# A change to a kernel

A Trainium2 kernel in raw Bass. Each change is traced through the code before it is run; then its result is given, and at the end why.

## The inputs

From the reference program:

~~~python
D_MODEL = 2048
BATCH = 1
SEQ = 256
DEPTH = 2
N_EVEN = (DEPTH + 1) // 2
N_ODD = DEPTH // 2
N_MEM = 256
RMS_EPS = 1e-6
D_FF = 4 * D_MODEL
DN_HEADS = 8
DN_HEAD_DIM = 128
DN_WIDTH = DN_HEADS * DN_HEAD_DIM
DN_CONV = 3
DN_CHUNK = 64
SC_WIDTH = D_MODEL - DN_WIDTH
SC_CONV = 3
EV_IN = 4 * DN_WIDTH + 4 * DN_HEADS + 3 * SC_WIDTH
EV_OUT = DN_WIDTH + SC_WIDTH
DSA_PATTERNS = ((128, 1), (512, 4), (2048, 16))
DSA_GROUPS = len(DSA_PATTERNS)
DSA_HEADS_PER_GROUP = 4
DSA_HEAD_DIM = 128
DSA_HEADS = DSA_GROUPS * DSA_HEADS_PER_GROUP
DSA_QKV = DSA_HEADS * DSA_HEAD_DIM
DSA_OUT = DSA_HEADS_PER_GROUP * DSA_HEAD_DIM
REL_BUCKETS = 32
REL_MAX_DIST = 1024
NEG_INF = -1e30
RW_HEADS = 8
RW_HEAD_DIM = 64
RW_WIDTH = RW_HEADS * RW_HEAD_DIM
RW_DECAY_LORA = 64
RW_AAA_LORA = 64
RW_GATE_LORA = 128
RW_SPLITS = (RW_WIDTH, RW_WIDTH, RW_WIDTH, RW_DECAY_LORA, RW_DECAY_LORA, RW_AAA_LORA, RW_AAA_LORA, RW_GATE_LORA)
RW_IN = sum(RW_SPLITS)
RW_GN_EPS = 64e-5
XA_HEADS = 4
~~~

The reference program's inputs, by name, type and shape:

~~~text
x: float32 [1, 256, 2048]
mem: float32 [1, 256, 2048]
rel_bias: float32 [32, 12]
norm_mix: float32 [2, 2048]
norm_xattn: float32 [2, 2048]
norm_mem: float32 [2, 2048]
norm_ffn: float32 [2, 2048]
xa_wq: float32 [2, 2048, 512]
xa_wk: float32 [2, 2048, 512]
xa_wv: float32 [2, 2048, 512]
xa_wo: float32 [2, 512, 2048]
xa_qn: float32 [2, 128]
xa_kn: float32 [2, 128]
ffn_w1: float32 [2, 2048, 8192]
ffn_w2: float32 [2, 8192, 2048]
ev_w_in: float32 [1, 2048, 7200]
ev_w_out: float32 [1, 2048, 2048]
dn_conv: float32 [1, 3072, 3]
dn_a_log: float32 [1, 2, 8]
dn_dt_bias: float32 [1, 2, 8]
dn_norm: float32 [1, 128]
sc_conv: float32 [1, 1024, 3]
od_w_in: float32 [1, 2048, 6528]
od_w_out: float32 [1, 1024, 2048]
ca_qn: float32 [1, 128]
ca_kn: float32 [1, 128]
rw_mu: float32 [1, 1920]
rw_w0: float32 [1, 2, 512]
rw_w2: float32 [1, 2, 64, 512]
rw_a0: float32 [1, 2, 512]
rw_a2: float32 [1, 2, 64, 512]
rw_g2: float32 [1, 128, 512]
rw_k_k: float32 [1, 512]
rw_k_a: float32 [1, 512]
rw_r_k: float32 [1, 8, 64]
rw_ln_w: float32 [1, 512]
rw_ln_b: float32 [1, 512]
~~~

## The kernel

This version passes the check below. Parts that the changes do not touch are left out, as marked.

~~~python
from contextlib import ExitStack
import concourse.bass as bass
from concourse import mybir
P = 128
D = 2048
S = 256
NT = S // P
KD = D // P
RAW = 4
SPLIT = 4
AHEAD = SPLIT
UNIT = 1024
# ... lines 13 to 35 left out
RW_F = RW_W // P
# ... lines 37 to 88 left out
def build(nc, x_in, mem_in, stream, small, wide, masks, bias_table, rel_bias, bias_line, bias_rows, x_out):
# ... lines 90 to 94 left out
    with ctx:
# ... lines 96 to 150 left out
        def R(at, *shape):
# ... lines 152 to 166 left out
        s_dve, s_act, s_pool = sem("s_dve"), sem("s_act"), sem("s_pool")
# ... lines 168 to 213 left out
        s_rc, s_rF, s_rRA, s_rbk, s_rM, s_rMAT, s_rbt, s_rBK, s_rz1, s_rz1s = (
            sem(n) for n in ("s_rc", "s_rF", "s_rRA", "s_rbk", "s_rM", "s_rMAT", "s_rbt", "s_rBK", "s_rz1", "s_rz1s"))
# ... lines 216 to 221 left out
        squares = W(8192, NT, D)
# ... lines 223 to 278 left out
        class Gemm:
# ... lines 280 to 296 left out
            def row_part(self, c, lhsT, first, last, k_tiles=KD, k_ready=None, after_unit=None, by_token=False):
                g = self.chunk0 + c
                acc = self.banks(c) if first == 0 else bank[2 * (g % 2):2 * (g % 2) + 2]
                for n in range(first, last):
# ... lines 301 to 306 left out
                    if (k % 2, t, j) == (0, 0, 0) or n == first:
# ... lines 308 to 409 left out
        def act_norm(act, name, hT_free, between=None):
# ... lines 411 to 413 left out
            nc.scalar.activation(squares[:, 0, :], x[:, 0, :], ACT.Square, accum_out=ss[:, 0:1]).then_inc(s_sq, 1)
# ... lines 415 to 417 left out
            if between:
                between()
            for b in range(8):
                act_hi_half(act, name, b, hT_hi)
        def dve_norm(dve, name, hT_free, between=None):
# ... lines 423 to 425 left out
            dve_step(nc.vector.tensor_tensor_reduce(out=squares[:, 1, :], in0=x[:, 1, :], in1=x[:, 1, :], scale=1.0,
# ... lines 427 to 435 left out
            if between:
                between()
# ... lines 438 to 837 left out
        def split_in_turn(write, eng, l, c, turn, last, which=range(8)):
# ... lines 839 to 905 left out
                            m = nc.vector.tensor_tensor(half, half, wide_bank(starts[name][0] + c, i)[:, 0:S], ADD)
                            if i % 2:
                                m.then_inc(taken, 1)
                        dve.wait_ge(s_uh, turn * 4 + (4 * FF_TURNS * l + c + 1))
                        nc.vector.tensor_tensor(u_lo[:, 4 * c:4 * c + 4, :].rearrange("p k s -> p (k s)"), usq[:, c],
                                                f32(u_hi[:, 4 * c:4 * c + 4, :].rearrange("p k s -> p (k s)")), SUB).then_inc(s_u, 1)
                        continue
                    banks, taken = chunk_banks(name, c)
                    halved = last and (l, c) == (1, 7)
                    if not halved:
                        dve.wait_ge(s_used, turn * FF_UNITS + chunk_done(name, c))
                    for t in range(NT):
                        if halved and t == 0:
                            dve.wait_ge(s_end, 1)
                        elif halved:
                            dve.wait_ge(s_used, turn * FF_UNITS + chunk_done(name, c))
                        cols = x[:, t, (c - 4) * 512:(c - 3) * 512]
                        nc.vector.scalar_tensor_tensor(out=cols, in0=banks[t][:, :], scalar=linv[:, t:t + 1], in1=cols,
                                                       op0=MULT, op1=ADD).then_inc(taken, 1)
            run_turns(dve, l, one_turn)
            next_lo[0] += FF_TURNS * FF_UNITS
            if l == 0:
                for b in range(6, 8):
                    dve_lo_half(dve, "mix1", b, hT_hi, hT_lo)
        SMALL, MASKS, HALF = 5, LEVELS - 1, P // 2
        HALVES = [slice(0, HALF), slice(HALF, P)]
        SIDES = [(HALVES[0], HALVES[1]), (HALVES[1], HALVES[0])]
        def side_of(ap, level, right):
            size = 1 << level
            if len(ap.shape) == 3:
                return ap.rearrange("p m (n two s) -> p m n two s", two=2, s=size)[:, :, :, int(right)]
            return ap.rearrange("p (n two s) -> p n two s", two=2, s=size)[:, :, int(right)]
        def level_mask(d, level):
            i = C["level"].start + (d * MASKS + level) * HALF
            return const[:, i:i + HALF].unsqueeze(1).broadcast_to([P, 4, HALF])
        def nth(group, level, d, first=0, count=LEVELS):
            return (group * count + level - first) * 2 + d + 1
        def iv_p_of(group, level, d):
            return nth(group, level, d, 1, LEVELS - 1)
        def act_inv_diag(act, group, AT, d):
            if group:
                act.wait_ge(iv_mt[d], group * MASKS)
            for rows in HALVES:
                m = nc.scalar.activation(iv_diag[rows, d], AT[rows, :, rows], ACT.Copy)
            m.then_inc(iv_a, 1)
        def pool_inv_mask(pool, group, views, level, d):
            MT = views[3]
            n = group * MASKS + level
            if n >= len(MT):
                before, its_level = divmod(n - len(MT), MASKS)
                pool.wait_ge(iv_p if its_level else iv_t,
                             iv_p_of(before, its_level, d) if its_level else nth(before, 0, d))
            if level == 0:
                pool.wait_ge(iv_a, 2 * group + d + 1)
            nc.gpsimd.tensor_tensor(MT[n % len(MT)][:, d], iv_diag[:, d], level_mask(d, level), MULT).then_inc(iv_mt[d], 1)
        def pe_inv_level(pe, group, views, AT, level, between):
            T, Tt, Pm, MT, _ = views
            for d in range(2):
                pe.wait_ge(iv_t, nth(group, level - 1, d))
                if level < MASKS:
                    pe.wait_ge(iv_mt[d], group * MASKS + level + 1)
                    mask = MT[(group * MASKS + level) % len(MT)]
                    for m in range(4):
                        for rows in HALVES:
                            i = nc.tensor.matmul(aux[d][rows, m * HALF:(m + 1) * HALF], lhsT=mask[rows, d, m, :],
                                                 rhs=T[rows, d, m, :], start=True, stop=True)
                else:
                    left, right = SIDES[d]
                    for m in range(4):
# ... lines 975 to 981 stand in the diff
                if level == MASKS:
                    left, right = SIDES[d]
                    for m in range(4):
# ... lines 985 to 990 stand in the diff
                    for j in range(2 if level == SMALL else 1):
                        for rows in HALVES:
                            lhsT, rhs = ((Tt[rows, d, m, :], side_of(Pm[rows, d, m], level, d == 1)),
                                         (Pm[rows, d, m, :], side_of(Tt[rows, d, m], level, d == 0)))[j]
                            at = (4 * j + m) * 32
# ... lines 996 to 1002 stand in the diff
                pe.wait_ge(s_rMAT, 4)
            if group == 0:
                pe.wait_ge(s_D, 2)
                pe.wait_ge(s_eg, 2)
            for level in range(1, LEVELS):
                pe_inv_level(pe, group, views, AT, level, between)
        def act_inv(act, group, views, between):
            _, Tt, Pm, _, Tf = views
            for level in range(1, LEVELS):
                for d in range(2):
                    act.wait_ge(iv_p, iv_p_of(group, level, d))
                    if iv_p_of(group, level, d) > 2:
                        act.wait_ge(iv_q, iv_p_of(group, level, d) - 2)
# ... lines 1016 to 1028 stand in the diff
            if group >= 2 and d == 0:
                dve.wait_ge(iv_f, group - 1)
            dve.wait_ge(iv_mt[d], group * MASKS + 1)
            eye = const[:, C["eye"]].unsqueeze(1).broadcast_to([P, 4, HALF])
            nc.vector.tensor_tensor(Tt[:, d], eye, MT[group * MASKS % len(MT)][:, d], SUB).then_inc(iv_tt, 1)
            dve.wait_ge(iv_tt, nth(group, 0, d, 0, SMALL))
            nc.vector.transpose(flat(T[:, d]), flat(Tt[:, d])).then_inc(iv_t, 1)
        def dve_inv(dve, group, views, between):
            T, Tt, Pm, MT, Tf = views
            flat = lambda v: v.rearrange("p m s -> p (m s)")
            for level in range(1, LEVELS):
                for d in range(2):
                    dve.wait_ge(iv_q, iv_p_of(group, level, d))
                    if level == MASKS:
                        left, right = SIDES[d]
                        nc.vector.tensor_scalar(Tf[left, d, :, right],
                                                aux[d][left, 2 * P:2 * P + 4 * HALF].rearrange("p (m n) -> p m n", n=HALF),
                                                -1.0, None, MULT).then_inc(iv_t, 1)
                        between(2 * level - 2 + d)
                        continue
                    for j, (dst, right) in enumerate(((T, d == 1), (Tt, d == 0))[:2 if level == SMALL else 1]):
                        v = side_of(dst[:, d], level, right)
                        got = aux[d][:, (2 + j) * P:(3 + j) * P].rearrange("p (m n s) -> p m n s", m=4, s=1 << level)
                        i = nc.vector.tensor_tensor(v, v, got, SUB)
                    i.then_inc(iv_t, 1)
                    if level < SMALL:
                        dve.wait_ge(iv_t, nth(group, level, d))
                        nc.vector.transpose(flat(Tt[:, d]), flat(T[:, d])).then_inc(iv_tt, 1)
                    between(2 * level - 2 + d)
        def pool_clear(Tf):
            return nc.gpsimd.memset(Tf, 0.0)
        dn_qT, dn_kT = W(0, DN_H, S), W(2048, DN_H, S)
        dn_k, dn_v = W(4096, NT, DN_W), W(6144, NT, DN_W)
        gate = W(8192, NT, DN_W)
        yscT = W(10240, 8, S)
        G = 12288
        stage = [W(G + 1032 * i, 4, S + 2) for i in range(2)]
        conv = [W(G + 2064 + 1024 * i, 4, S) for i in range(2)]
        cgate = W(G + 4112, 4, S)
        abT = W(17408, S)[0:32]
        dn_vT = W(6144, DN_H, S)
        sc_conv = W(G + 2048, 4, S)
        q_sq, k_sq = M(2048, NT, DN_H, P), M(0, NT, DN_H, P)
        dn_AT = [M(3072, 2, 4, P), W(G, 2, 4, P)]
        dn_Tt = [R(1024, 2, 4, P), W(G + 2048, 2, 4, P)]
        QKT = [M(2048, 2, 4, P), H(0, 2, 4, P)]
        Dm = M(0, 2, 4, P)
        qTg = [H(1024, 2, 2, P), H(1536, 2, 2, P)]
        eg = W(G + 3584, 2, 2, P)
        vb1, vb2, kd1, vn1, vn2, S1 = (H(2560 + 512 * i, 2, 2, P) for i in range(6))
        dn_inv = [(V(at, 2, 4, HALF), V(at + 512, 2, 4, HALF), W(G + 3072, 2, 4, HALF),
                   [W(G + 4096 + 512 * i, 2, 4, HALF) for i in range(4)] + [H(6144 + 512 * i, 2, 4, HALF) for i in range(2)], Tt)
                  for V, at, Tt in ((W, G + 1024, dn_Tt[0]), (H, 7168, dn_Tt[1]))]
        o_tok = W(6144, NT, DN_H, P)
        o_sq = H(5632, NT, 2, P)
        y_tok = W(G + 2048, NT, DN_H, P)
        def stat(at, n=32):
            return st[:, 128 + at:128 + at + n].rearrange("p (t n) -> p t n", t=NT)
        abv, beta, xb, ax, soft, decay_g = stat(0, 64), stat(64), stat(96), stat(128), stat(160), stat(192)
        ea = st[:, 128 + 224:128 + 240]
        cum, ecum = stat(240, 64), stat(304, 64)
        dn_ms, dn_sd, dn_rn = stat(368), stat(400), stat(432)
        rq = stat(464, 16)
        abk, nec, ncum = stat(480), stat(512), stat(544)
        kds = stat(0)
        o_ss, o_ms, o_sd, o_r = (st[:, 128 + 576 + 16 * i:128 + 592 + 16 * i] for i in range(4))
        FIRST = (0, 1)
        N_SC = 6
        decay_rows = W(17664, NT, 8, 16)
        def conv_w(name, tile, tap):
# ... lines 1099 to 1111 left out
        def pe_even(pe):
# ... lines 1113 to 1118 left out
                nc.tensor.matmul(out, lhsT=ab_hi[:, cols], rhs=hT_hi[:, k, :], start=k == 0, stop=False)
                nc.tensor.matmul(out, lhsT=ab_hi[:, cols], rhs=hT_lo[:, k, :], start=False, stop=False)
                m = nc.tensor.matmul(out, lhsT=ab_lo[:, cols], rhs=hT_hi[:, k, :], start=False, stop=k == KD - 1)
            m.then_inc(s_ab, 1)
            def turn_gates(u):
                if u == 3:
                    pe.wait_ge(s_abv, 1)
                    for t in range(NT):
                        m = nc.tensor.transpose(aux[1][:, 32 * t:32 * t + 32], abT[:, t * P:(t + 1) * P], ident[0:32, 0:32])
                    m.then_inc(s_ab, 1)
            qkv.column_chunk(1)
            qkv.column_chunk(2, after_unit=turn_gates)
            for c in range(3, 6):
                qkv.column_chunk(c)
            for c in range(2):
                Gemm(pe, "ev_gate").row_chunk(c, hT_tile, after_unit=lambda u, c=c: pe_delta_head(pe, c - 2, u))
            for c in range(N_SC):
                Gemm(pe, "ev_sc").column_chunk(c, after_unit=lambda u, c=c: pe_delta_head(pe, c, u))
            ev_out = Gemm(pe, "ev_out")
            def row_tile(k, t):
                return hT_tile((SC_TILE + DN_TILE)[k], t)
            def early_rows(first, last):
                ev_out.row_part(0, row_tile, first, last, k_ready=lambda k: pe.wait_ge(s_yT, SC_READY[k]))
            for hp in range(DN_GROUPS):
                def between(slot):
                    for step in range(5):
                        if hp and slot == DN_PE["tail"][step]:
                            pe_delta_tail(pe, hp - 1, step)
                    for d in range(2):
                        for piece in PIECES[d]:
                            if hp + 1 < DN_GROUPS and slot == DN_PE[piece][d]:
                                pe_delta_pre(pe, hp + 1, d, piece)
                    if slot == 20 or (slot == 23 and hp + 1 < DN_GROUPS):
                        pe.wait_ge(s_D, min(2 * hp + 4, 2 * DN_GROUPS))
                        pe_fill(bank[7], 4 if slot == 20 else 5)
                    elif slot == 23:
                        pe.wait_ge(s_os, DN_GROUPS - 1)
                        early_rows(0, 6)
                pe_inv(pe, hp, dn_inv[hp % 2], [dn_AT[hp % 2][:, d] for d in range(2)], between)
            for step in range(5):
                pe_delta_tail(pe, DN_GROUPS - 1, step)
                if step < 4:
                    early_rows(6 + EARLY_ROWS[step], 6 + EARLY_ROWS[step + 1])
            def turn_heads(u):
                if u > 1:
                    return
                pe.wait_ge(s_y, u + 1)
                for b in range(2 * u, 2 * u + 2):
                    for i in range(2):
                        for t in range(NT):
                            m = nc.tensor.transpose(aux[b][:, (2 * i + t) * P:(2 * i + t + 1) * P],
                                                    y_tok[:, t, 2 * b + i, :], ident)
                    m.then_inc(s_yt, 1)
            def first_chunks(out):
                half = KD // 2 * NT * 3
                early_rows(24, half)
                pe.wait_ge(s_os, DN_GROUPS)
                out.row_part(1, row_tile, 0, half, after_unit=turn_heads)
                out.row_part(0, row_tile, half, 2 * half, k_ready=lambda k: pe.wait_ge(s_yT, 5 + (k - KD // 2) // 2))
                out.row_part(1, row_tile, half, 2 * half)
                return 2
            pe_out_cross(pe, 0, "ev_out", KD, row_tile, first_chunks)
        EARLY_ROWS = (0, 4, 8, 14, 18)
        SC_READY = (1, 2, 2, 3, 3, 4, 4, 4)
        SC_TILE, DN_TILE = (4, 12, 13, 14, 15, 5, 6, 7), (0, 1, 2, 3, 8, 9, 10, 11)
        DN_GROUPS = 4
        OUT_BANK = (0, 0, 0, 2)
        def tail_bank(hp, n):
            return bank[n + (6 if hp + 1 == DN_GROUPS else 0)]
# ... lines 1188 to 1194 stand in the diff
            return {"cum": bank[cum_bank], "mask": bank[cum_bank + 1], "kk": bank[pair], "kq": bank[pair + 1]}
        def pe_delta_head(pe, c, u):
            if (c, u) == (-1, 0):
                pe.wait_ge(s_silu, 6)
                pe.wait_ge(s_abv, 2)
                pe_delta_turn(pe, dn_vT, 0)
            elif (c, u) == (0, 1):
                pe_delta_turn(pe, dn_kT, 4)
            elif (c, u) == (1, 1):
                pe_delta_turn(pe, dn_qT, 8)
            elif (c, u) == (2, 1):
                pe.wait_ge(s_g, 1)
                pe.wait_ge(s_kv_a, 12)
                for t in range(NT):
                    for kind, masks_ in enumerate(((1, 3), (2, 0))):
                        for d in range(2):
                            at = t * 32 + kind * 16 + 8 * d
                            m = nc.tensor.matmul(aux[1][:, at:at + 8], lhsT=const_of("causal", masks_[d]),
                                                 rhs=decay_g[:, t, 8 * d:8 * d + 8], start=True, stop=True)
                m.then_inc(s_head_pe, 1)
                for d in range(2):
                    for t in range(NT):
                        m = nc.tensor.matmul(aux[2][:, (2 * d + t) * P:(2 * d + t + 1) * P], lhsT=eightfold(decay_rows, t),
                                             rhs=const_of("causal", 2 * d + 1), start=True, stop=True)
                m.then_inc(s_head_pe, 1)
            elif (c, u) == (3, 1):
                pe.wait_ge(s_head_act, 1)
                for d in range(2):
                    for piece in ("cum", "mask"):
                        pe_delta_pre(pe, 0, d, piece)
            elif (c, u) == (4, 1):
                for piece in ("kk", "kq"):
                    pe_delta_pre(pe, 0, 0, piece)
        def pe_delta_turn(pe, src, before):
            for b in range(4):
                if before:
                    pe.wait_ge(s_kv_a, before - 3 + b)
                for t in range(NT):
                    for i in range(2):
                        m = nc.tensor.transpose(aux[b][:, (2 * t + i) * P:(2 * t + i + 1) * P],
                                                src[:, 2 * b + i, t * P:(t + 1) * P], ident)
                m.then_inc(s_kvt, 1)
        def pe_delta_pre(pe, hp, d, piece):
            out = pre_banks(hp, d)[piece]
            if hp == 0 and piece in ("kk", "kq"):
                pe.wait_ge(s_D, 2)
            elif piece in ("kk", "kq"):
                pe.wait_ge(s_AT, 2 * hp)
            elif hp == 1 and d == 0:
                pe.wait_ge(s_AT, 2)
            elif hp:
                pe.wait_ge(s_eg if piece == "cum" else s_D, 2 * hp + d)
            if hp == 1 and piece == "kk":
                wait_chunks_taken(pe, after("ev_sc"))
            if piece in ("cum", "mask"):
                pe.wait_ge(s_head_dve, 2)
                if piece == "mask":
                    nc.tensor.matmul(four(out), lhsT=eye_r[:, :], rhs=neg_r[:, d:d + 1, :].broadcast_to([P, 4, P]),
                                     start=True, stop=False)
                for i in range(2):
                    h = 2 * hp + i
                    own = pick[:, 8 * d + h:8 * d + h + 1].broadcast_to([P, P])
                    m = nc.tensor.matmul(out[:, i * S:(i + 1) * S], lhsT=own, rhs=rowsT[:, d, :], start=piece == "cum",
                                         stop=piece == "cum" or i == 1)
                m.then_inc(s_pre if piece == "cum" else s_mask, 1)
                return
            for i in range(2):
                h = 2 * hp + i
                for t in range(NT):
# ... lines 1264 to 1268 left out
        def pe_delta_tail(pe, hp, step):
# ... lines 1270 to 1304 left out
            else:
                pe.wait_ge(s_vn2s, hp + 1)
                pe.wait_ge(s_qtg, 2 * hp + 2)
                for t in range(NT):
                    d1, d2 = (0, 1) if t == 0 else (1, 0)
                    for i in range(2):
                        out = bank[OUT_BANK[hp]][:, (2 * t + i) * P:(2 * t + i + 1) * P]
                        qkt = QKT[hp % 2]
# ... lines 1313 to 1316 left out
        def take_turned(act, dst, first):
            act.wait_ge(s_kvt, first + 4)
# ... lines 1319 to 1322 left out
        def act_even(act):
# ... lines 1324 to 1399 left out
            for hp in range(DN_GROUPS):
                def between(slot):
                    for step in range(3):
                        if hp and slot == DN_ACT["tail"][step]:
                            act_delta_tail(act, hp - 1, (step,))
                    for d in range(2):
                        if hp + 1 < DN_GROUPS and slot == DN_ACT["pre"][d]:
                            act_delta_pre(act, hp + 1, d)
                        if hp + 1 < DN_GROUPS and slot == DN_ACT["diag"][d]:
                            act_delta_diag(act, hp + 1, d)
                    if hp + 1 == DN_GROUPS and slot == 6:
                        act_output_hi(act, 0)
                    if hp + 1 == DN_GROUPS and 7 <= slot < 7 + AHEAD:
                        act.wait_ge(s_o, DN_GROUPS - 1)
                        hi_upto(act, starts["ev_out"][1] + slot - 6)
                act_inv(act, hp, dn_inv[hp % 2], between)
# ... lines 1416 to 1479 left out
        def dve_even(dve):
# ... lines 1481 to 1574 left out
            for d in range(2):
                dve_inv_first(dve, 0, dn_inv[0], d)
            take_output(5)
            for hp in range(DN_GROUPS):
                def between(slot):
                    if hp and slot == DN_DVE["R"]:
                        dve_delta_R(dve, hp - 1)
                    if hp and slot == DN_DVE["out"]:
                        dve_delta_out(dve, hp - 1)
                    if hp and slot == DN_DVE["squares"]:
                        dve_delta_squares(dve, hp - 1)
                    for d in range(2):
                        if hp + 1 < DN_GROUPS and slot == DN_DVE["QKT"][d]:
                            dve_delta_QKT(dve, hp + 1, d)
                        if hp + 1 < DN_GROUPS and slot == DN_DVE["AT"][d]:
                            dve_delta_AT(dve, hp + 1, d)
                        if hp + 1 < DN_GROUPS and slot == DN_DVE["first"][d]:
                            dve_inv_first(dve, hp + 1, dn_inv[(hp + 1) % 2], d)
                    if hp + 1 == DN_GROUPS and 7 <= slot < 7 + AHEAD:
                        lo_upto(dve, starts["ev_out"][1] + slot - 6)
                    if hp + 1 == DN_GROUPS and slot == 8:
                        dve_output_lo(dve, 0)
                dve_inv(dve, hp, dn_inv[hp % 2], between)
# ... lines 1598 to 1624 left out
        def dve_delta_QKT(dve, hp, d):
            dve.wait_ge(s_kkq, hp + 1)
            dve.wait_ge(s_D, 2 * hp + d + 1)
            for m, t, j in each_of(hp, d):
                nc.vector.scalar_tensor_tensor(out=QKT[hp % 2][:, d, m], in0=pre_banks(hp, d)["kq"][:, m * P:(m + 1) * P],
# ... lines 1630 to 1724 left out
        osc = [W(16128, DSA_G, S), W(16896, DSA_G, S), R(6656, DSA_G, S)]
# ... lines 1726 to 2042 left out
        kn_wide = R(2048, NT * RW_H, RW_N)
# ... lines 2044 to 2046 left out
        wide_w = R(4096, 2560)
        w2, a2, g2, w0 = (wide_w[:, WD[n]] for n in ("w2", "a2", "g2", "w0"))
        rpr = W(16640, RW_F, S)
        MAT = [V(0, 2, 4, 4, P) for V in (R, H)]
        RA = [V(4096, 2, NT, 2, P) for V in (R, H)]
        btl, ktl = ([V(at, 2, NT, P) for V in (R, H)] for at in (5120, 5632))
        rw_Tt = [R(6144, 2, 4, P), W(11264, 2, 4, P)]
        Fx, BK = H(6144, 2, NT, 3, P), H(7680, 2, 2, P)
        rw_inv = [(V(at, 2, 4, HALF), V(at + 512, 2, 4, HALF), W(12288, 2, 4, HALF),
                   [W(13312 + 512 * i, 2, 4, HALF) for i in range(6)], Tt)
                  for V, at, Tt in ((R, 7168, rw_Tt[0]), (W, 10240, rw_Tt[1]))]
# ... lines 2058 to 2068 left out
        def pe_rwkv(pe):
# ... lines 2070 to 2117 left out
            for f in range(RW_F):
                def between(slot):
                    if f == 0 and slot in (3, 7):
                        pe.wait_ge(s_rMAT, 4)
                        pe_fill(bank[1], 7 if slot == 3 else 10)
                    if f == 0 and slot == 20:
                        pe.wait_ge(s_early_x, 2)
                    if slot == 20 or (f in (1, 2) and slot == 23):
                        pe_fill(bank[0], 4 if slot == 20 else 7)
                    if f == RW_F - 1 and slot == 23:
                        pe.wait_ge(s_rMAT, 8 * RW_F)
                        pe_early(pe, 2, 0, range(2))
                    if f == 0 and slot == RW_FIRST["bonus PE"]:
                        pe_rwkv_bonus(pe)
                    for step in range(6):
                        if f and slot == RW_PE["tail"][step]:
                            pe_rwkv_tail(pe, f - 1, step)
                    if f + 1 < RW_F and slot == RW_PE["cum"]:
                        pe_rwkv_cum(pe, f + 1)
                    for d in range(2):
                        if f + 1 < RW_F and slot == RW_PE["pairs"][d]:
                            pe_rwkv_pairs(pe, f + 1, d)
                pe_inv(pe, 4 + f, rw_inv[f % 2], [MAT[f % 2][:, d, :, 0, :] for d in range(2)], between)
# ... lines 2141 to 2183 left out
        def dve_early(dve, c, t):
            if (c, t) == (1, 1):
                dve.wait_ge(s_lo, starts["od_early"][1] + EARLY["od_early"])
            else:
                dve.wait_ge(s_early, c + t)
            cols = x[:, t, c * 512:(c + 1) * 512]
            nc.vector.tensor_tensor(cols, cols, early_bank(c, t)[:, :], ADD).then_inc(s_early_x, 1)
        RW_PE = {'tail': (0, 1, 4, 8, 9, 10), 'cum': 0, 'pairs': (15, 21)}
        RW_ACT = {'tail': (0, 0, 1, 4, 5), 'pre': (1, 4), 'diag': (9, 11)}
        RW_DVE = {'state': 1, 'out': 4, 'mean': 5, 'variance': 8, 'scales': 9, 'pre': (4, 5), 'pairs': (7, 7, 9, 9), 'first': (9, 11)}
# ... lines 2194 to 2298 left out
        FIRST_T = (0, 1)
        Y_BANK = (1, 1, 1, 2)
        def act_rwkv(act):
# ... lines 2302 to 2321 left out
            for f in range(RW_F):
                def between(slot):
                    for step in range(5):
                        if f and slot == RW_ACT["tail"][step]:
                            act_rwkv_tail(act, f - 1, step)
                    for d in range(2):
                        if f + 1 < RW_F and slot == RW_ACT["pre"][d]:
                            act_rwkv_pre(act, f + 1, d)
                        if f + 1 < RW_F and slot == RW_ACT["diag"][d]:
                            act_rwkv_diag(act, f + 1, d)
                    if f + 1 == RW_F and 7 <= slot < 7 + AHEAD:
                        act.wait_ge(s_o, 4 + RW_F - 1)
                        hi_upto(act, starts["od_out"][1] + slot - 6)
                    if f + 1 == RW_F and slot == 10:
                        act.wait_ge(s_oms, RW_F)
                        nc.scalar.activation(norm_of(gsd, 0, 3), norm_of(gms, 0, 3), ACT.Sqrt).then_inc(s_osd, 1)
                act_inv(act, 4 + f, rw_inv[f % 2], between)
            for step in range(5):
                act_rwkv_tail(act, RW_F - 1, step)
            act.wait_ge(s_o, 4 + RW_F)
            for b in range(2):
                nc.scalar.activation(hT_hi[:, 2 * b:2 * b + 2, :], ycT[:, 2 * b:2 * b + 2, :], ACT.Copy).then_inc(s_ysp, 1)
            for b in range(2):
                if b:
                    act.wait_ge(s_oms, RW_F + 1)
                    nc.scalar.activation(norm_of(gsd, 3, 1), norm_of(gms, 3, 1), ACT.Sqrt).then_inc(s_osd, 1)
                act.wait_ge(s_yt, b + 5)
                nc.scalar.activation(hT_hi[:, 4 + 2 * b:6 + 2 * b, :], aux[b][:, :].rearrange("p (h s) -> p h s", s=S),
                                     ACT.Copy).then_inc(s_ysp, 1)
            act_out_cross(act, 1, "od_out")
        def act_rwkv_pre(act, f, d):
            act.wait_ge(s_rc, 2 * f + d + 1)
            v = bank[6 + d][:, :].rearrange("p (t k s) -> p t k s", t=NT, k=2)
            nc.scalar.activation(Fx[:, d, :, 0:2, :], v, ACT.Exp, scale=-KAPPA)
            nc.scalar.activation(Fx[:, d, :, 2, :], v[:, :, 0, :], ACT.Exp, scale=KAPPA).then_inc(s_rF, 1)
        def act_rwkv_diag(act, f, d):
            act.wait_ge(s_rMAT, 8 * f + 4 * d + 4)
            act_inv_diag(act, 4 + f, MAT[f % 2][:, d, :, 0, :], d)
        def act_rwkv_tail(act, f, step):
            c4 = lambda v: v.rearrange("p d i e -> p (d i e)")
            if step == 0:
                act.wait_ge(s_rbt, f + 1)
                nc.scalar.activation(BK.rearrange("p d k c -> p (d k) c"), four(bank[0]), ACT.Copy).then_inc(s_rBK, 1)
            elif step == 1:
                act.wait_ge(s_rz1, f + 1)
                nc.scalar.activation(c4(Z1), bank[1][:, 0:256], ACT.Copy).then_inc(s_rz1s, 1)
            else:
                ready, src, dst, scale, done = ((s_vn1, 1, U1, -1.0, s_vn1s), (s_kS, 1, Z2, 1.0, s_R),
                                                (s_vn2, 0, U2, -1.0, s_vn2s))[step - 2]
                act.wait_ge(ready, f + 5)
                nc.scalar.activation(c4(dst), bank[src][:, 0:256], ACT.Copy, scale=scale).then_inc(done, 1)
        def dve_shift(dve, src, dst, tile0, n):
            for i in range(n):
                m = nc.vector.tensor_scalar(dst[:, i], src[:, i, 1:S + 1], mid_w[:, tile0 + i:tile0 + i + 1], None, MULT)
            dve_step(m)
            for at in (0, 2):
                for i in range(n):
                    m = nc.vector.scalar_tensor_tensor(out=dst[:, i], in0=src[:, i, at:at + S],
                                                       scalar=side_w[:, tile0 + i:tile0 + i + 1], in1=dst[:, i],
                                                       op0=MULT, op1=ADD)
                if at == 0:
                    dve_step(m)
            m.then_inc(s_rw, 1)
        def dve_rwkv(dve):
            dve.wait_ge(s_oyc, len(ITEMS))
            dve.wait_ge(s_tables, 48)
            w0v = w0.rearrange("p (d n) -> p d n", d=2)
            for d in range(2):
                for t in range(NT):
                    dve.wait_ge(s_rwm, 2 * d + t + 1)
                    nc.vector.tensor_tensor(lw[:, t, d, :], bank[4 + 2 * d + t][:, :], w0v[:, d], ADD).then_inc(s_rlw0, 1)
            for b in range(2):
                dve.wait_ge(s_kkm, b + 2)
                for i in range(2):
                    j = Q["rw_kk"].start + 2 * b + i
                    m = nc.vector.scalar_tensor_tensor(out=kkT[:, 2 * b + i, :], in0=krT[:, 2 * b + i, :], scalar=par[:, j:j + 1],
                                                       in1=bank[2 + b][:, i * S:(i + 1) * S], op0=MULT, op1=MULT)
                m.then_inc(s_kk, 1)
            dve_rwkv_keys(dve, 0)
            for b in range(2):
                dve.wait_ge(s_rvt, b + 1)
                nc.vector.tensor_copy(rv[:, :, 2 * b * P:(2 * b + 2) * P],
                                      bank[4 + b][:, :].rearrange("p (t n) -> p t n", t=NT)).then_inc(s_rv, 1)
# ... lines 2405 to 2416 stand in the diff
                        if f == 0 and slot == RW_FIRST["keys"][later - 1]:
                            dve_rwkv_keys(dve, later)
                    for step in range(2):
                        if f == 0 and slot == RW_FIRST["bonus"][step]:
                            dve_rwkv_bonus(dve, step)
                    if f == 0 and slot == 8:
                        dve_early(dve, 1, 1)
                    if f and slot == RW_DVE["state"]:
# ... lines 2425 to 2436 stand in the diff
                    for d in range(2):
                        for half in range(2):
                            if f + 1 < RW_F and slot == RW_DVE["pairs"][2 * d + half]:
                                dve_rwkv_pairs(dve, f + 1, d, range(2 * half, 2 * half + 2))
                        if f + 1 < RW_F and slot == RW_DVE["first"][d]:
                            dve_inv_first(dve, 5 + f, rw_inv[(f + 1) % 2], d)
                    if f + 1 == RW_F and 7 <= slot < 6 + AHEAD:
                        lo_upto(dve, starts["od_out"][1] + slot - 6)
                dve_inv(dve, 4 + f, rw_inv[f % 2], between)
            dve_rwkv_state(dve, RW_F - 1)
            dve_rwkv_norm(dve, 0, 3, 2)
            dve_early(dve, 2, 0)
            for b in range(2):
                dve.wait_ge(s_ysp, b + 9)
                nc.vector.tensor_tensor(hT_lo[:, 2 * b:2 * b + 2, :], ycT[:, 2 * b:2 * b + 2, :],
                                        f32(hT_hi[:, 2 * b:2 * b + 2, :]), SUB).then_inc(s_yT, 1)
            dve_rwkv_out(dve, RW_F - 1)
            dve_rwkv_mean(dve, RW_F - 1)
            dve_rwkv_variance(dve, RW_F - 1)
            dve_early(dve, 2, 1)
            lo_upto(dve, starts["od_out"][1] + AHEAD)
            dve_rwkv_norm(dve, 3, 1, 3)
            for b in range(2):
                dve.wait_ge(s_ysp, b + 11)
                nc.vector.tensor_tensor(hT_lo[:, 4 + 2 * b:6 + 2 * b, :], aux[b][:, :].rearrange("p (h s) -> p h s", s=S),
                                        f32(hT_hi[:, 4 + 2 * b:6 + 2 * b, :]), SUB).then_inc(s_yT, 1)
            dve_out_cross(dve, 1, "od_out")
        def dve_rwkv_keys(dve, f):
            j = Q["rw_ka"].start + f
            for d in range(2):
                dve.wait_ge(s_ra, 2 * f + d + 1)
                m = nc.vector.tensor_scalar(kdT[:, d, f, :], aT[:, d, f, :], par[:, j:j + 1], one_ka[:, f:f + 1], MULT, ADD)
            dve_step(m)
            for d in range(2):
                m = nc.vector.tensor_tensor(kdT[:, d, f, :], kdT[:, d, f, :], krT[:, f, :], MULT)
            m.then_inc(s_kd, 1)
        def dve_rwkv_bonus(dve, step):
            if step == 0:
                dve.wait_ge(s_kd, RW_F)
                dve_step(nc.vector.tensor_tensor(rpr, kdT[:, 0], kdT[:, 1], ADD))
                for f in range(RW_F):
                    j = Q["rw_rk"].start + f
                    m = nc.vector.scalar_tensor_tensor(out=rpr[:, f, :], in0=rpr[:, f, :], scalar=par[:, j:j + 1],
                                                       in1=rT[:, f, :], op0=MULT, op1=MULT)
                m.then_inc(s_pr, 1)
            else:
                dve.wait_ge(s_prm, 1)
                nc.vector.tensor_copy(bon, bank[0][:, 0:16].rearrange("p (t h) -> p t h", t=NT)).then_inc(s_bon, 1)
        def dve_rwkv_pre(dve, f, d):
            dve.wait_ge(s_rF, 2 * f + d + 1)
            nc.vector.tensor_tensor(RA[f % 2][:, d, :, 0, :], f_cols(kkT, f), Fx[:, d, :, 1, :], MULT)
            nc.vector.tensor_tensor(RA[f % 2][:, d, :, 1, :], f_cols(rT, f), Fx[:, d, :, 0, :], MULT).then_inc(s_rRA, 1)
        def dve_rwkv_scales(dve, f):
            for d in range(2):
                t1, last, first = FIRST_T[d], (P - 1, 0)[d], (0, P - 1)[d]
                dve_step(nc.vector.reciprocal(sc0[:, d:d + 1], Fx[:, d, 1 - t1, 1, first:first + 1]))
                m = nc.vector.tensor_tensor(scl[f % 2][:, d:d + 1], sc0[:, d:d + 1], Fx[:, d, t1, 0, last:last + 1], MULT)
            dve_step(m)
        def dve_rwkv_pairs(dve, f, d, which):
            for n in which:
                m_ = (0, 2, 1, 3)[n]
                dve.wait_ge(s_rM, 8 * f + 4 * d + n + 1)
                i0 = C["causal"].start + 256 * d
                mask = const[:, i0:i0 + 256].unsqueeze(1).broadcast_to([P, 2, 256])
                nc.vector.tensor_tensor(MAT[f % 2][:, d, m_].rearrange("p (two k) s -> p two (k s)", two=2),
                                        pair_banks(f, d)[m_][:, :].rearrange("p (two k) -> p two k", two=2),
                                        mask, MULT).then_inc(s_rMAT, 1)
        def dve_rwkv_state(dve, f):
            dve.wait_ge(s_S, f + 5)
            for d in range(2):
# ... lines 2507 to 2567 left out
        def pool_odd(pool):
# ... lines 2569 to 2575 left out
            for f in range(RW_F):
                for d in range(2):
                    for level in range(2):
                        pool_inv_mask(pool, 4 + f, rw_inv[f % 2], level, d)
                for level in range(2, MASKS):
                    for d in range(2):
                        pool_inv_mask(pool, 4 + f, rw_inv[f % 2], level, d)
# ... lines 2583 to 2657 left out
    level = np.zeros((P, 2, LEVELS - 1, half), np.float32)
# ... lines 2659 to 2781 left out
~~~

## The check

Each version is built for the chip and then run in the instruction-level simulator with its race detector on. The run must end, and the outputs must be finite and agree with the reference within bounds. A version can fail by a data race, a semaphore race, a deadlock, NaN or inf, wrong values, a read of memory that it has not written, or a refusal by the build. The simulator fills memory that was never written with NaN and refuses most reads of bytes that still belong to an earlier tile.

## Change 1, to the kernel above

~~~diff
--- before.py
+++ after.py
@@ -975,7 +975,6 @@
                         i = nc.tensor.matmul(aux[d][right, m * HALF:(m + 1) * HALF], lhsT=AT[d][left, m, right],
                                              rhs=T[left, d, m, :], start=True, stop=True)
                 i.then_inc(iv_p, 1)
-            for d in range(2):
                 between(4 * level - 4 + d)
             for d in range(2):
                 pe.wait_ge(iv_ps, iv_p_of(group, level, d))
@@ -985,6 +984,7 @@
                         i = nc.tensor.matmul(aux[d][left, 2 * P + m * HALF:2 * P + (m + 1) * HALF], lhsT=Pm[right, d, m, :],
                                              rhs=Tt[right, d, m, :], start=True, stop=True)
                     i.then_inc(iv_q, 1)
+                    between(4 * level - 2 + d)
                     continue
                 pe.wait_ge(iv_tt, nth(group, level - 1, d, 0, SMALL))
                 for m in range(4):
@@ -996,7 +996,6 @@
                             out = aux[d][rows, 2 * P + at:2 * P + at + 32].rearrange("p (n s) -> p n s", s=1 << level)
                             i = nc.tensor.matmul(out, lhsT=lhsT, rhs=rhs, start=True, stop=True)
                 i.then_inc(iv_q, 1)
-            for d in range(2):
                 between(4 * level - 2 + d)
         def pe_inv(pe, group, views, AT, between):
             if group == 4:
@@ -1016,13 +1015,13 @@
                     rows = SIDES[d][1] if level == MASKS else slice(0, P)
                     nc.scalar.activation(Pm[rows, d], aux[d][rows, 0:4 * HALF].rearrange("p (m n) -> p m n", n=HALF),
                                          ACT.Copy).then_inc(iv_ps, 1)
+                    between(2 * level - 2 + d)
                     if level == MASKS and d:
                         for dd in range(2):
                             act.wait_ge(iv_t, nth(group, SMALL, dd))
                             for rows in HALVES:
                                 m = nc.scalar.activation(Tf[rows, dd, :, rows], Tt[rows, dd], ACT.Copy)
                         m.then_inc(iv_f, 1)
-                    between(2 * level - 2 + d)
         def dve_inv_first(dve, group, views, d):
             T, Tt, _, MT, _ = views
             flat = lambda v: v.rearrange("p m s -> p (m s)")
@@ -1188,7 +1187,7 @@
         PIECES = (("cum", "mask", "kk", "kq"), ("cum", "mask"))
         DN_PE = {'tail': (0, 1, 3, 7, 9), 'cum': (0, 13), 'mask': (2, 13), 'kk': (0,), 'kq': (10,)}
         DN_ACT = {'tail': (0, 1, 3), 'pre': (1, 7), 'diag': (9, 11)}
-        DN_DVE = {'R': 1, 'out': 3, 'squares': 5, 'QKT': (5, 8), 'AT': (7, 9), 'first': (9, 11)}
+        DN_DVE = {'R': 1, 'out': 3, 'squares': 10, 'QKT': (5, 8), 'AT': (7, 9), 'first': (9, 11)}
         def pre_banks(hp, d):
             cum_bank = 4 if hp == 0 and d == 1 else 6
             pair = 2 if hp else 6
@@ -2405,12 +2404,15 @@
             dve.wait_ge(s_kk, 2)
             for d in range(2):
                 dve_rwkv_pre(dve, 0, d)
+            dve_rwkv_pairs(dve, 0, 0, range(2))
+            dve_early(dve, 1, 0)
+            dve_rwkv_pairs(dve, 0, 0, range(2, 4))
+            dve_rwkv_pairs(dve, 0, 1, range(1))
             dve_rwkv_scales(dve, 0)
-            dve_early(dve, 1, 0)
-            for d in range(2):
-                dve_rwkv_pairs(dve, 0, d, range(4))
-            for d in range(2):
-                dve_inv_first(dve, 4, rw_inv[0], d)
+            dve_rwkv_pairs(dve, 0, 1, range(1, 2))
+            dve_inv_first(dve, 4, rw_inv[0], 0)
+            dve_rwkv_pairs(dve, 0, 1, range(2, 4))
+            dve_inv_first(dve, 4, rw_inv[0], 1)
             for f in range(RW_F):
                 def between(slot):
                     for later in range(1, RW_F):
@@ -2425,12 +2427,15 @@
                         dve_rwkv_state(dve, f - 1)
                     if f and slot == RW_DVE["out"]:
                         dve_rwkv_out(dve, f - 1)
+                    for d in range(2):
+                        if 0 < f < RW_F - 1 and slot == RW_DVE["pre"][d] + 1:
+                            dve_rwkv_pre(dve, f + 1, d)
                     if f and slot == RW_DVE["mean"]:
                         dve_rwkv_mean(dve, f - 1)
                     if f and slot == RW_DVE["variance"]:
                         dve_rwkv_variance(dve, f - 1)
                     for d in range(2):
-                        if f + 1 < RW_F and slot == RW_DVE["pre"][d]:
+                        if f == 0 and slot == RW_DVE["pre"][d]:
                             dve_rwkv_pre(dve, f + 1, d)
                     if f + 1 < RW_F and slot == RW_DVE["scales"]:
                         dve_rwkv_scales(dve, f + 1)
~~~

### Trace

1. The diff, in order.
 - `pe_inv_level`, P part: `between(4 * level - 4 + d)` moves inside the `d` loop. It now runs after `iv_p` of its own `d`, before the other side's product.
 - `pe_inv_level`, q part: `between(4 * level - 2 + d)` moves inside too, with a call before the `continue` at level MASKS. Both hunks concern `aux[0..1]`, `iv_p`, `iv_q` and every bank used in the slots.
 - `act_inv`: slot 11 moves ahead of the `Tf` copies and `iv_f`.
 - `DN_DVE['squares']`: 5 becomes 10; this touches `o_sq` and the output statistics.
 - `dve_rwkv` start: pairs, `dve_early(1, 0)`, `dve_rwkv_scales(0)` and the two `dve_inv_first` calls are interleaved; this touches `MAT[0]`, `s_rMAT`, `s_early_x`, `iv_tt` and `iv_t`.
 - `dve_rwkv` slots: for f = 1, 2 `dve_rwkv_pre` moves from slots 4, 5 to 5, 6; f = 0 keeps 4, 5.

2. Slot numbering. SMALL is 5, level MASKS follows it, and slots 20 and 23 are used, so MASKS = 6 and LEVELS = 7. PE at level L has slots 4L-4, 4L-3 (P) and 4L-2, 4L-1 (q). ACT and DVE have 2L-2, 2L-1. Every slot is called once: level 6 q takes the new call at 22 and 23, then `continue`, so nothing is called twice. Levels 1 to 5 reach the last line.

3. Does a PE even slot wait on something that needs the other side's product? Such a cycle needs ACT at level L, d=1 (P slots), or ACT/DVE work behind q d=1 of that level.
 - DN slot 0: `cum` waits `s_AT` 2 for the second head pair, or `s_eg` 2*hp; `kk` waits `s_AT` 2*hp. Those pieces were made in the previous group (`AT` at DVE slots 7, 9), or, for the second head pair, before group 0's loop. For hp 1, `wait_chunks_taken` needs `take_output(5)`, which DVE issues after both `dve_inv_first` calls and before group 0's loop. No dependence on P d=1 shows.
 - DN slot 2 `mask`: `s_AT` 2 or `s_D`, old values. Slot 10 `kq`: `s_AT`, already met.
 - DN slot 20: `s_D` min(2hp+4, 8); ACT's `pre` is at slots 1 and 7, so it belongs to level 4. Closed.

4. RWKV tail at PE slots 0, 1, 4, 8, 9, 10, ACT at 0, 0, 1, 4, 5. At PE slot 8 (level 3, after P d=0) ACT slot 4 is reachable: it needs `iv_p` (3,0) and `iv_q` (2,0), both issued. PE slot 10 comes after q (3,0); ACT slot 5 needs `iv_p` (3,1), issued before slot 9, and `iv_q` (2,1). PE slot 4 needs at most ACT slot 1 at level 1. DVE `out` at slot 4 needs `iv_q` (3,0), issued before PE slot 10. The bodies of the PE tail steps are left out, but the printed ACT waits fit this chain.
 PE slot 20 with f = 0 waits `s_early_x` 2. The second count comes at DVE slot 8, level 5 d=0, whose `iv_q` is long issued.

5. DVE and PE around slot 21. DVE slot 9 waits `s_rM` for the pairs of d=1, made at PE slot 21. PE reaches it after P (6,1), which needs `iv_t` of (5,1); that increment precedes `between(9)`. No cycle.

6. PSUM banks of the inverse. P (L,d) writes `aux[d]`, ACT reads it after `iv_p`, PE waits `iv_ps` before q, DVE reads after `iv_q`, and PE waits `iv_t` before the next P. This chain is per side. Slot work between sides uses other banks in the printed tables (0 to 3, 6, 7), apart from `cum_bank` 4 for hp 0, guarded by `s_D` 2 and `s_eg` 2 in group 0.

7. ACT slot 11 before `iv_f`. It issues `act_delta_diag(hp+1, 1)` or `act_rwkv_diag(f+1, 1)`. The latter waits `s_rMAT` 8(f+1)+8, reached at DVE slot 9, which needs PE slot 21. That PE slot precedes any wait on `iv_ps` of level 6, and both `iv_ps` increments precede ACT slot 11. Does something upstream need this group's `iv_f`? `dve_inv_first` of the next group waits `iv_f >= group - 1`, which excludes the current group. The Pool masks for the diagonal wait `iv_mt[d]` of the current group, already produced. The `Tf` copies still wait `iv_t` of SMALL and read `Tt`, which alternates by group. `hi_upto` stops at slot 10. No cycle.

8. Squares at DVE slot 10. `dve_delta_out` is at slot 3, so its data are there. `o_sq` is `H(5632, ...)` of 512 words, ending at 6144; the last of the six H tiles ends at 5632 and the masks start at 6144. The next `dve_delta_out` is a group later. Should the squares step feed `s_os`, PE's wait at slot 23 for 3 is still safe: DVE slot 10 needs `iv_q` (6,0), issued before slot 22. The body is left out.

9. RWKV start. The pairs calls cover (0,0): 0,1,2,3 and (0,1): 0,1,2,3, once each and in order, so `s_rMAT` counts as before.
 `dve_inv_first(4, d=0)` now precedes pairs 2, 3 of d=1. It waits `iv_mt[0] >= 25`: Pool masks d=0 levels 0 and 1 first, with `iv_a` 9 for level 0, and ACT's diagonal d=0 needs `s_rMAT` 4, already given. d=1's `iv_a` 10 is asked later, and DVE gives its pairs before `first(4, 1)`. `iv_tt` and `iv_t` order stays d=0, d=1.

10. What does PE do earlier? Formerly `iv_t` of (4, 0, d=0) implied all eight pair reads; now six. PE writes `aux[0]` at level 1 after that, with `s_rMAT` 4 explicitly waited. Then slot 0 runs `pe_rwkv_cum(1)`, whose results ACT reads from `bank[6 + d]`, while pair reads 7 and 8 may still be pending. Are those reads in bank 6 or 7? `pair_banks` and the waits of `pe_rwkv_cum` are left out. The DN counterpart does carry an explicit wait (`s_AT` 2) for this reuse, but that does not settle it. An open risk, not a finding. In steady groups, `iv_t` is a count: level 1 d=0 of group g+1 needs 14(g+1)+1, met only after level 6 d=1 of group g, so all pairs of slot 9 are done.

11. Scales and `Fx`. ACT overwrites `Fx` for f=1 after `s_rc` 3, from PE slot 0. That slot needs `iv_t` of `first(4, 0)`, issued after `dve_rwkv_scales(0)`, which ends in `dve_step`. For f = 1, 2, `pre` at slots 5, 6 still precedes `scales` at 9. PE pairs d=0 at slot 15 follow q (4,1), and DVE slot 6 needs only q (4,0). f = 3 prepares nothing; f = 0 prepares 1. Every f+1 is covered once.

12. `dve_early(1, 0)` now comes after two pairs. If the PE pairs waited for `s_early_x` 1 to free a bank before those two pairs, a deadlock would follow. Those lines are left out and no printed wait shows it.

13. Weighing. No printed line yields a cycle or lost ordering; waits and counts are kept. The riskiest new access is the early `pe_rwkv_cum(1)` beside the last two pair reads: a PSUM race if unguarded. The group-4 `s_rMAT` 4 wait closes only the `aux` part; the rest depends on unseen waits. Next comes a deadlock over `s_early_x`. The forecast is a pass, with a race as the main alternative.

Verdict before the run: it passes the check (chance of passing: 72 in 100).

### Result

The version passed the check. It also gave the right result on a Trainium2 chip.

## Why change 1 passed

A near version failed with a data race:

~~~text
RaceCondition: Single-core race (core 0)
WRITE(hwork_66) without proper synchronization with prior op READ(hwork_66) which is DVE instruction #1316, but this WRITE is only synchronized with DVE instructions through #1315.
Prior Instruction I-23097 : DVE Reciprocal out=[dt.float32@st_57_set+392:[[768, 128], [1, 1]]] in=[dt.float32@hwork_66_set+6656:[[8192, 128], [1, 1]]]  update:S[s_dve]++1
Current Instruction I-19792 : ACT Activation wait:S[s_rc]>=3 out=[dt.float32@hwork_66_set+6144:[[8192, 128], [384, 2], [1, 256]]] in=[dt.float32@bank6_set:[[512, 128], [1, 512]], 0, -0.6065306597126334, 0] func=ActivationFunctionType.Exp 
~~~

From that version to this one:

~~~diff
--- before.py
+++ after.py
@@ -2408,9 +2408,10 @@
             dve_early(dve, 1, 0)
             dve_rwkv_pairs(dve, 0, 0, range(2, 4))
-            dve_rwkv_pairs(dve, 0, 1, range(3))
+            dve_rwkv_pairs(dve, 0, 1, range(1))
+            dve_rwkv_scales(dve, 0)
+            dve_rwkv_pairs(dve, 0, 1, range(1, 2))
             dve_inv_first(dve, 4, rw_inv[0], 0)
-            dve_rwkv_pairs(dve, 0, 1, range(3, 4))
+            dve_rwkv_pairs(dve, 0, 1, range(2, 4))
             dve_inv_first(dve, 4, rw_inv[0], 1)
-            dve_rwkv_scales(dve, 0)
             for f in range(RW_F):
                 def between(slot):
@@ -2425,13 +2426,16 @@
                     if f and slot == RW_DVE["state"]:
                         dve_rwkv_state(dve, f - 1)
-                    for d in range(2):
-                        if f + 1 < RW_F and slot == RW_DVE["pre"][d if f == 0 else 0]:
-                            dve_rwkv_pre(dve, f + 1, d)
                     if f and slot == RW_DVE["out"]:
                         dve_rwkv_out(dve, f - 1)
+                    for d in range(2):
+                        if 0 < f < RW_F - 1 and slot == RW_DVE["pre"][d] + 1:
+                            dve_rwkv_pre(dve, f + 1, d)
                     if f and slot == RW_DVE["mean"]:
                         dve_rwkv_mean(dve, f - 1)
                     if f and slot == RW_DVE["variance"]:
                         dve_rwkv_variance(dve, f - 1)
+                    for d in range(2):
+                        if f == 0 and slot == RW_DVE["pre"][d]:
+                            dve_rwkv_pre(dve, f + 1, d)
                     if f + 1 < RW_F and slot == RW_DVE["scales"]:
                         dve_rwkv_scales(dve, f + 1)
~~~

The tightest place is the reuse of `Fx` at the start of `dve_rwkv`. `dve_rwkv_scales(dve, 0)` reads `Fx[:, d, 1 - t1, 1, ...]` in its reciprocals. ACT's `act_rwkv_pre` for f = 1 overwrites `Fx` after `s_rc` 3, and the printed code has no wait of ACT on those reads' own increment. The order that reaches furthest down the DVE order comes through PE. ACT issues that overwrite for d = 0 at its slot 1, after its own wait on `iv_p` of group 4, level 1, d = 1. PE raises that count only after its wait on `iv_t` of level 0, d = 1. The second path, from `iv_t` of d = 0 over slot 0 and `pe_rwkv_cum(pe, 1)` to `s_rc` (body left out), reaches less far down the DVE order.

The `iv_t` of d = 1 is made by `dve_inv_first(dve, 4, rw_inv[0], 1)`. In this version the scales stand before both first calls, and both reciprocals pass through `dve_step`.

The near version put the scales after both first calls. Its message names the pair: DVE Reciprocal of `hwork_66` at +6656, and the ACT Exp writing from +6144 with `wait:S[s_rc]>=3`; ACT was synchronized only through DVE #1315, the read is #1316. The rule, that a write needs proper synchronization with the earlier read, comes from the message. The kernel before the change had the scales before `dve_early(dve, 1, 0)`, hence before both first calls, and slot 0 ran after P of both sides. The later move of `dve_rwkv_pre` is not needed to explain this message.

The trace in hindsight. The forecast was right. Step 11 decided it: it names the `Fx` overwrite after `s_rc` 3 and the first call that follows the scales, though step 13 ranks another access as riskiest.

Step 11 is right in "DVE slot 6 needs only q (4,0)": slot 6 is level 4, d = 0, and its wait is `iv_q` at `iv_p_of(group, 4, 0)`. Step 7 misplaces one wait: `pool_inv_mask` does not wait on `iv_mt[d]`. ACT does, in `act_inv_diag`, and since that count is already produced, the step's conclusion stands.

The pass settles, for the checker, the doubts of step 10 (pair reads beside the early `pe_rwkv_cum`) and step 12 (a wait on `s_early_x`). Steps 4, 8, 10, 11 and 12 rested partly on left-out bodies.

To carry over. When a read is moved later in an engine's order, check that it is still issued and completed before the last increment that the overwriting engine's chain waits for, here the scales' reads of `Fx` before the `iv_t` of the second first call.
